# A change to a kernel

A Trainium2 kernel in raw Bass. Each change is traced through the code before it is run; then its result is given, and at the end why.

## The inputs

From the reference program:

~~~python
D_MODEL = 1024
BATCH = 1
SEQ = 256
DEPTH = 2
POOL_GROUPS = 4
POOL_GROUP_DIM = 64
POOL_WINDOWS = (2, 4, 8, 16)
POOL_DIM = POOL_GROUPS * POOL_GROUP_DIM
ATT_HEADS = 8
HEAD_DIM = 64
ATT_DIM = ATT_HEADS * HEAD_DIM
MOBA_BLOCK = 256
MOBA_TOPK = 3
MOBA_Q_CHUNK = 64
ROPE_THETA = 10000.0
SGU_GROUPS = 4
SGU_GROUP_DIM = 64
SGU_DIM = SGU_GROUPS * SGU_GROUP_DIM
SGU_CHUNK = 128
CONV_DIM = 256
CONV_WIDTH = 31
N_BRANCH = 4
FF_DIM = -(-8 * D_MODEL // (3 * 256)) * 256
IN_DIM = POOL_DIM + 3 * ATT_DIM + 2 * SGU_DIM + 2 * CONV_DIM
EPS = 1e-6
NEG = -1e30
kernel_name = 'hybrid_pool_moba_sgu_conv_gated_block'
_drawn_inputs = setup_inputs
def setup_inputs(seed: int = 0) -> dict:
    key = jax.random.key(seed)
    ks = jax.random.split(key, 32)
    L, D = DEPTH, D_MODEL
    def nrm(k, shape, scale):
        return jax.random.normal(k, shape, jnp.float32) * scale
    x = nrm(ks[0], (BATCH, SEQ, D), 1.0)
    positions = (jax.random.randint(ks[1], (BATCH, 1), 0, 1024) + jnp.arange(SEQ)[None, :]).astype(jnp.int32)
    return {
        'x': x,
        'positions': positions,
        'norm_mix_g': 1.0 + nrm(ks[2], (L, D), 0.05),
        'w_in': nrm(ks[3], (L, D, IN_DIM), D ** -0.5),
        'w_gate': nrm(ks[4], (L, D, N_BRANCH * D), D ** -0.5),
        'b_gate': nrm(ks[5], (L, N_BRANCH * D), 0.1),
        'pool_w': nrm(ks[6], (L, POOL_GROUPS, POOL_GROUP_DIM, POOL_GROUP_DIM), POOL_GROUP_DIM ** -0.5),
        'pool_scale': 1.0 + nrm(ks[7], (L, POOL_DIM), 0.1),
        'sgu_norm_g': 1.0 + nrm(ks[8], (L, SGU_DIM), 0.05),
        'sgu_norm_b': nrm(ks[9], (L, SGU_DIM), 0.02),
        'sgu_w': nrm(ks[10], (L, SGU_GROUPS, SGU_CHUNK, SGU_CHUNK), SGU_CHUNK ** -0.5),
        'sgu_b': 1.0 + nrm(ks[11], (L, SGU_GROUPS, SGU_CHUNK), 0.1),
        'conv_w': nrm(ks[12], (L, CONV_WIDTH, CONV_DIM), CONV_WIDTH ** -0.5),
        'conv_b': nrm(ks[13], (L, CONV_DIM), 0.02),
        'conv_norm_g': 1.0 + nrm(ks[14], (L, CONV_DIM), 0.05),
        'conv_norm_b': nrm(ks[15], (L, CONV_DIM), 0.02),
        'w_proj_a': nrm(ks[16], (L, POOL_DIM, D), POOL_DIM ** -0.5),
        'w_proj_b': nrm(ks[17], (L, ATT_DIM, D), ATT_DIM ** -0.5),
        'w_proj_c': nrm(ks[18], (L, SGU_DIM, D), SGU_DIM ** -0.5),
        'w_proj_d': nrm(ks[19], (L, CONV_DIM, D), CONV_DIM ** -0.5),
        'w_o': nrm(ks[20], (L, D, D), D ** -0.5),
        'norm_ffn_g': 1.0 + nrm(ks[21], (L, D), 0.05),
        'w_ffn_in': nrm(ks[22], (L, D, 2 * FF_DIM), D ** -0.5),
        'w_ffn_out': nrm(ks[23], (L, FF_DIM, D), FF_DIM ** -0.5),
        'final_norm_g': 1.0 + nrm(ks[24], (D,), 0.05),
    }
def setup_inputs(seed=0):
    import zlib
    import numpy as np
    out = dict(_drawn_inputs(seed))
    spreads = {}
    factors = {'sgu_norm_g': 3.877,
     'sgu_norm_b': 8.0,
     'conv_b': 3.351,
     'conv_norm_b': 6.914,
     'conv_norm_g': 3.013}
    for name, (base, spread) in spreads.items():
        noise = np.random.default_rng([zlib.crc32(name.encode()), seed]).standard_normal(out[name].shape)
        drawn = base * np.exp(spread * noise) if base else spread * noise
        out[name] = __import__('jax').numpy.asarray(drawn.astype(out[name].dtype))
    for name, factor in factors.items():
        out[name] = (out[name] * factor).astype(out[name].dtype)
    return out
~~~

## The kernel

This version passes the check below. Parts that the changes do not touch are left out, as marked.

~~~python
from contextlib import ExitStack
import numpy as np
import concourse.bass as bass
from concourse import mybir
ALU = mybir.AluOpType
ACT = mybir.ActivationFunctionType
AX = mybir.AxisListType
F32 = mybir.dt.float32
F32R = mybir.dt.float32r
BF16 = mybir.dt.bfloat16
I32 = mybir.dt.int32
P = 128
# ... lines 13 to 30 left out
U_GATE_D = U_PROJ_A + 5
U_WO = U_GATE_D + 4
U_FFN = U_WO + 4
# ... lines 34 to 36 left out
FF_ITERS = 4
U_LOOP = U_FFN + 2
U_TAIL = U_LOOP + 6 * FF_ITERS
J_TAIL = 1 + 2 * FF_ITERS
ORDER_A = (0, 1, 3, 2)
def gate_of(u):
    if U_GATE <= u < U_PROJ_A:
        i, dp = divmod(u - U_GATE, 4)
        return GATE_BRANCH[i], dp
    if U_GATE_D <= u < U_WO:
        return 3, u - U_GATE_D
    return None
LINE = 16
SLACK = 8 * LINE
def ffn_kind(u):
    if u < U_LOOP:
        return "GU"[u - U_FFN]
    return "O" if u == UNITS - 1 else "GUO"[(u - U_LOOP) % 3]
NARROW, NATURAL = (1, 7), (7, 1)
FFN_OUT = ((7, 5), (6, 6))
def home(l, u):
    if u >= U_FFN and ffn_kind(u) == "O":
        lines = FFN_OUT[l]
    elif u >= U_GATE or W_IN_UNITS[u][0] not in ("sgu_v", "v0", "v1"):
        lines = NARROW
    else:
        lines = NATURAL if W_IN_UNITS[u][0] == "sgu_v" else (0, 0)
    return LINE * lines[0], LINE * lines[1]
ATT = (10, 12, 14, 17)
SCORES_AT = (10, 10, 14, 14)
# ... lines 67 to 80 stand in the diff
BANKS = {b: bank_users(b) for b in range(4)}
FFN_FROM = [len(BANKS[b]) for b in range(4)]
for b in range(4):
    BANKS[b] += [f"ffn{j}" for j in range(b % 2, FF_STEPS, 2)]
# ... lines 85 to 91 stand in the diff
ACT_TAPS = {7: 4, 8: 4, 9: 2, 10: 2, 13: 3, 14: 2, 15: 3, 16: 4, 17: 3, 18: 4}
ROWS = {"pool_scale": (0, 2), "conv_b": (2, 2), "conv_norm_g": (4, 2), "conv_norm_b": (6, 2), "conv_w": (8, 62),
        "b_gate": (70, 32)}
N_ROWS = 102
DVE_CHAIN = 141
POOL_CHAIN_PER_LAYER = 10
TAIL_LINKS = 3
LAST_ORDER = (0, 2, 1, 3)
def spread_sum(l, n):
    return (l, n) != (0, 0)
FFN_BLOCKS = [tuple(range(32 * i // 24, 32 * (i + 1) // 24)) for i in range(24)]
ROWS_OUT = ((slice(0, 512),), (slice(0, 256), slice(256, 512)))
def build(nc, T, out, inv_freq, inv_count):
    L, D, IN_DIM = T["w_in"].shape
    S = T["x"].shape[1]
    FF = T["w_ffn_out"].shape[1]
    KT = D // P
    TT = S // P
    CW = T["conv_w"].shape[1]
    HP = 4
    SCALE = float(HEAD_DIM) ** -0.5
    assert FF == FF_STEPS * UC and UNITS % RING == 0 and U_LOOP % RING == 2
    with ExitStack() as ctx:
        def sb(name, shape, dt=F32):
            return ctx.enter_context(nc.sbuf_tensor(name, shape, dt))
        def sem(name):
            return ctx.enter_context(nc.semaphore(name))
        raw = [sb(f"raw{s}", [P, 8 * UC]) for s in range(RING)]
        w_hi = [sb(f"w_hi{s}", [P, 8 * UC + SLACK], F32R) for s in range(RING)]
        w_lo = [sb(f"w_lo{s}", [P, 8 * UC + SLACK], F32R) for s in range(RING)]
# ... lines 122 to 129 left out
        y_hi = sb("y_hi", [P, 10, S], F32R)
        y_lo = sb("y_lo", [P, 10, S], F32R)
# ... lines 132 to 146 left out
        prob_blocks = [[nc.dram_tensor(f"prob_blocks{l}{hp}", [P, 6 * P], F32).ap() for hp in range(HP)] for l in range(L)]
# ... lines 148 to 197 left out
        banks = ctx.enter_context(nc.psum_tensor("bank", [P, 8, 512], F32))
        bank = [banks[:, b, :] for b in range(8)]
# ... lines 200 to 205 left out
        bank_free = [sem(f"bank_free{b}") for b in range(8)]
# ... lines 207 to 251 left out
        pt_out = [sem(f"pt_out{hp}") for hp in range(HP)]
        pt_in = [sem(f"pt_in{hp}") for hp in range(HP)]
        pv_done = sem("pv_done")
        yhi_ready = sem("yhi_ready")
# ... lines 256 to 300 left out
        def free_at(l, b, what, after=False):
            return l * len(BANKS[b]) + (BANKS[b].index(what) + (2 if after else 1))
# ... lines 303 to 312 left out
        def low(b):
            return bank[b][:, :].rearrange("p (f s) -> p f s", f=2)
# ... lines 315 to 318 left out
        def first_turned(k):
            return low(1)[:, 0, :] if k == 1 else low(4 + k // 2)[:, k % 2, :]
# ... lines 321 to 357 left out
        def _(sp):
# ... lines 359 to 372 left out
            def move_blocks(l, hp):
                sp.wait_ge(blocks_turned, l * HP + hp + 1)
                sp.dma_start(prob_blocks[l][hp], turned[hp % 2]).then_inc(pt_out[hp], 16)
                sp.wait_ge(pt_out[hp], 16 * (l + 1))
                if hp == 1:
                    sp.wait_ge(s_done, (l + 1) * 2 * HP)
# ... lines 379 to 395 left out
            def ffn_load(l, kind, j, slot, use):
# ... lines 397 to 400 left out
                else:
                    load(l, slot, use, down(l, j), n=D)
# ... lines 403 to 422 left out
            for l in range(L):
                for u in range(U_FFN):
# ... lines 425 to 437 left out
                    elif gate_of(u):
                        branch, dp = gate_of(u)
                        load(l, slot, use, cols(T["w_gate"], l, branch * D + dp * UC))
                    elif u in (U_PROJ_A, U_PROJ_C, U_PROJ_D):
                        w = T["w_proj_" + {U_PROJ_A: "a", U_PROJ_C: "c", U_PROJ_D: "d"}[u]]
                        load(l, slot, use, w[l].rearrange("(k p) n -> p k n", p=P), n=D)
                    elif u < U_WO:
                        load(l, slot, use, T["w_proj_b"][l].rearrange("(j k p) n -> j p k n", p=P, k=2)[u - U_PROJ_B],
                             n=D)
                    else:
                        kh, c = divmod(u - U_WO, 2)
# ... lines 449 to 470 left out
        def _(pool):
# ... lines 472 to 510 left out
            for l in range(L):
# ... lines 512 to 544 left out
                for i in range(8):
                    dp = i % 4
                    b, which = (4 + dp, "C") if i < 4 else (dp, "B")
# ... lines 548 to 552 left out
        def _(act):
# ... lines 554 to 561 left out
            def copy(o, i):
                return nc.scalar.activation(o, i, ACT.Copy)
            def split(l, u, use=None):
                slot, use = u % RING, u // RING if use is None else use
                act.wait_ge(raw_full[slot], (l * USES + use + 1) * 16)
                act.wait_ge(w_used[slot], l * USES + use + 1)
                copy(split_parts(l, u, slot)[0], raw[slot][:, :]).then_inc(hi_ready[slot], 1)
# ... lines 569 to 579 left out
            def rms_copy():
                act.wait_ge(rms_done, 1)
                copy(rms_b[:, 0, :], bank[6][:, 0:S]).then_inc(bank_free[6], 1)
            def unit_done(l, u):
                act.wait_ge(w_used[u % RING], l * USES + (u // RING + 2))
            def evac(l, u):
                b = u % 4
                if u < 4:
                    unit_done(l, u)
                    copy(qk[:, 2 * u:2 * u + 2, :], low(b)).then_inc(bank_free[b], 1)
                elif u == 4:
                    unit_done(l, u)
                    act.wait_ge(diag_ready, l + 1)
                    for t in range(TT):
                        last = nc.scalar.activation(zv[:, t, :], low(b)[:, t, :], ACT.Gelu_apprx_tanh,
                                                    scale=rms_t[:, t:t + 1])
                    last.then_inc(bank_free[b], 1)
                elif u == 8:
                    unit_done(l, u)
                    for t in range(TT):
                        nc.scalar.activation(v_sb[:, t, :], bank[V_BANK[t]][:, :], ACT.Copy, scale=rms_t[:, t:t + 1])\
# ... lines 601 to 618 left out
                elif u == U_WO:
                    merged_hi(l, 3)
                elif u in (U_WO + 2, U_WO + 3):
                    if u == U_WO + 2:
# ... lines 623 to 631 left out
            def merged_hi(l, i):
                act.wait_ge(merged_ready, l * 4 + i + 1)
                copy(y_hi[:, 2 * i:2 * i + 2, :], gates[:, 2 * i:2 * i + 2, :]).then_inc(act_hi_ready, 1)
            def tables():
                act.wait_ge(angles_ready, 1)
                nc.scalar.activation(sin_r[:, 0, :], angles[:, 0, :], ACT.Sin)
                nc.scalar.activation(cos_r[:, 0, :], angles[:, 1, :], ACT.Sin).then_inc(table_ready, 1)
            def misc(l, u):
                if l == 0 and 1 <= u < 4:
                    keep_x(3 - u)
                if u == 1 and l > 0:
                    tables()
                if u == 4:
                    if l == 0:
                        act.wait_ge(par_done, 1)
                    else:
                        act.wait_ge(rows_turned, 16)
                    turned_rows = bank[6] if l == 0 else rows_t
                    r0, k = ROWS["conv_w"][0], ROWS["conv_w"][1] + ROWS["b_gate"][1]
                    if l == 0:
                        copy(gains[:, L * KT:2 * L * KT], bank[6][:, N_ROWS:N_ROWS + L * KT])
                    copy(par[:, 0:r0], turned_rows[:, 0:r0])
                    nc.scalar.activation(par[:, r0:r0 + k], turned_rows[:, r0:r0 + k], ACT.Copy, scale=0.5)
                    r0 = ROWS["conv_norm_g"][0]
                    nc.scalar.activation(half_cn[:, :], turned_rows[:, r0:r0 + 4], ACT.Copy, scale=0.5)\
                        .then_inc(bank_free[6], 1)
                    act.wait_ge(bank_free[6], free_at(l, 6, "par", True))
                if u == 3 and l == 0:
                    rms_copy()
                if u == FOLD_AT + 2:
                    act.wait_ge(yc_ready, l + 1)
                    copy(y_hi[:, 6:8, :], yc_f).then_inc(yhi_ready, 1)
                if u == POOL_AT:
                    for b in POOL_BANK:
# ... lines 666 to 673 stand in the diff
                    for i in range(2):
                        b = SCORE_BANK[hp] + i
                        scores = bank[b][:, 0:3 * P].rearrange("p (c b k) -> p c b k", c=3, k=32)
                        for q, cs in enumerate((slice(0, 1), slice(1, 3))):
                            c = 2 * q + i
                            last = nc.scalar.activation(head_blocks(probs, i)[:, cs, :, :], scores[:, cs, :, :], ACT.Exp,
                                                        scale=SCALE, bias=nmx[:, c:c + 1], accum_out=den[:, c:c + 1])
                        last.then_inc(bank_free[b], 1)
                if u - 1 in ATT:
                    hp = ATT.index(u - 1)
                    act.wait_ge(rden_ready, l * HP + hp + 1)
                    for i in range(2):
                        for q, cs in enumerate((slice(0, 1), slice(1, 3))):
                            c = 2 * q + i
                            o = head_blocks(probs, i)[:, cs, :, :]
                            last = nc.scalar.activation(o, o, ACT.Copy, scale=rden[:, c:c + 1])
                    last.then_inc(probs_ready, 1)
                if u == 23:
                    act.wait_ge(conv_in, 64 * (l + 1))
                    for f in range(2):
                        nc.scalar.activation(yd_f[:, f, :].rearrange("p (t a x) -> p t a x", t=TT, a=4),
                                             conv_t.rearrange("p (a f t x) -> p f t a x", a=4, f=2, t=TT)[:, f, :, :, :],
                                             ACT.Identity, scale=half_cn[:, f:f + 1], bias=half_cn[:, 2 + f:3 + f])\
                            .then_inc(yd_scaled, 1)
                    act.wait_ge(yd_scaled, 2 * (l + 1))
                    nc.scalar.activation(swish_t[:, :, :], yd_f[:, :, :], ACT.Tanh).then_inc(swish_ready, 1)
                if u == 24:
                    act.wait_ge(yd_ready, l + 1)
                    copy(y_hi[:, 8:10, :], yd_f[:, :, :]).then_inc(yhi_ready, 1)
                if u in ACT_TAPS:
# ... lines 704 to 713 left out
            def pool_out(l):
                act.wait_ge(pool_done, l + 1)
                for f in range(2):
                    c = ROWS["pool_scale"][0] + f
                    nc.scalar.activation(ya_f[:, f, :], bank[POOL_BANK[f]][:, 0:S], ACT.Copy, scale=par[:, c:c + 1])\
                        .then_inc(bank_free[POOL_BANK[f]], 1)
            def ffn_silu(l, odd, nth):
                act.wait_ge(bank_free[odd], l * len(BANKS[odd]) + (nth + (FFN_FROM[odd] + 2)))
                nc.scalar.activation(ff_g, ff_g, ACT.Silu).then_inc(silu_done, 1)
            def ffn_hi(l, odd, nth):
                b = 2 + odd
                act.wait_ge(bank_free[b], l * len(BANKS[b]) + (nth + (FFN_FROM[b] + 2)))
                copy(ff_hi[:, odd, :, :], ff_a).then_inc(ffhi_ready, 1)
            def quarter(u, i):
                act.wait_ge(quarter_in[u][i] if i < 3 else raw_full[u], 16)
                act.wait_ge(w_used[u], 1)
                copy(split_parts(0, u, u, UC)[0][:, 2 * i:2 * i + 2, :], kview(raw[u])[:, 2 * i:2 * i + 2, :])\
# ... lines 731 to 737 left out
            def first_rows():
                def w_row(k):
                    return copy(split_parts(0, 0, 0, UC)[0][:, k, :], kview(raw[0])[:, k, :])
# ... lines 741 to 748 left out
            def unit2_halves():
# ... lines 750 to 752 left out
                copy(hi[:, 0:4, :], kview(raw[2])[:, 0:4, :]).then_inc(half_hi, 1)
                act.wait_ge(raw_full[2], 16)
                copy(hi[:, 4:8, :], kview(raw[2])[:, 4:8, :]).then_inc(hi_ready[2], 1)
            act.wait_ge(pre_const, 4)
            copy(junk[:, 0, 0:1], ones[:, 0:1])
# ... lines 758 to 765 left out
            def keep_x(i):
                copy(x_res[:, 2 * i:2 * i + 2, :], low(4 + i)).then_inc(bank_free[4 + i], 1)
            def first_norm():
                for i in range(4):
                    act.wait_ge(act_lo_ready, i + 1)
                    nc.scalar.activation(sq[:, 2 * i:2 * i + 2, :], low(4 + i), ACT.Square).then_inc(sq_done, 1)
                keep_x(3)
            first_norm()
            for l in range(L):
                if l > 0:
                    split(l, 0)
                    split(l, 1)
# ... lines 778 to 781 left out
                    split(l, 2)
                for u in range(U_FFN):
# ... lines 784 to 788 left out
                    if not urgent:
                        split(l, u + 3)
                    evac(l, u)
                    misc(l, u)
                    if urgent:
                        split(l, u + 3)
                    if l == 0 and u == 3:
                        tables()
                split(l, U_FFN + 3)
                ffn_silu(l, 0, 0)
                ffn_hi(l, 0, 0)
                def ffn_unit(l, base_u, use0, it, c):
                    ahead = c + 2
                    split(l, base_u + ahead, use0 + ((base_u + ahead) // RING - base_u // RING))
# ... lines 803 to 812 left out
            def last_square(n):
# ... lines 814 to 818 left out
                nc.scalar.activation(junk[:, dp, :], bank[4 + dp][:, :], ACT.Square, accum_out=ssq[:, dp:dp + 1])\
                    .then_inc(ssq_ready, 1)
            def root(t):
                act.wait_ge(ssq_ready, 2 * t + 2)
                act.wait_ge(base_ready, t + 1)
                nc.scalar.activation(st[:, 4 + t:5 + t], ssq[:, 2 + t:3 + t], ACT.Sqrt, scale=1.0 / D,
# ... lines 825 to 841 left out
        def _(pe):
# ... lines 843 to 848 left out
            def bank_wait(l, b, what):
                pe.wait_ge(bank_free[b], free_at(l, b, what))
            def unit(l, u, b, a_hi=act_hi, a_lo=act_lo):
                slot = u % RING
                hi, lo = split_parts(l, u, slot, UC)
                for f in range(2):
                    fs = slice(f * P, f * P + P)
                    for k in range(KT):
                        last = mm3(low(b)[:, f, :], hi[:, k, fs], lo[:, k, fs], a_hi[:, k, :], a_lo[:, k, :],
                                   k == 0, k == KT - 1)
                last.then_inc(w_used[slot], 1)
            def unit_pair(l, u, b, ks, halves=range(2)):
                (hi, lo), a_hi, a_lo = split_parts(l, u, u % RING, UC), act_hi, act_lo
                for f in halves:
                    fs = slice(f * P, f * P + P)
                    for k in ks:
                        last = mm3(low(b)[:, f, :], hi[:, k, fs], lo[:, k, fs], a_hi[:, k, :], a_lo[:, k, :],
# ... lines 866 to 872 left out
            def unit_natural(l, u, b):
                slot = u % RING
                hi, lo = split_parts(l, u, slot, UC)
                for t in range(TT):
                    ts = slice(t * P, t * P + P)
                    for k in range(KT):
                        o = low(b)[:, t, :]
# ... lines 880 to 883 left out
            def unit_tokens(l, u, half, out_banks):
                slot = u % RING
                hi, lo = split_parts(l, u, slot, 512)
                for t in range(TT):
                    ts, o = slice(t * P, t * P + P), bank[out_banks[t]][:, :]
# ... lines 889 to 894 left out
            def unit_wo(l, u, kh, c):
                slot = u % RING
                hi, lo = split_parts(l, u, slot, 512)
                for f in range(4):
                    fs = slice(f * P, f * P + P)
                    for k in range(4):
                        kk = 4 * kh + k
                        last = mm3(low(2 * c + f // 2)[:, f % 2, :], hi[:, k, fs], lo[:, k, fs], y_hi[:, kk, :],
                                   y_lo[:, kk, :], kk == 0 and f % 2 == 0, kk == KT - 1, skip=True)
# ... lines 904 to 906 left out
            def last_rows(l, u, b0, in_hi, in_lo, first, last_k, done=None, order=range(4)):
                slot = u % RING
                hi, lo = split_parts(l, u, slot, D)
                for nth, dp in enumerate(order):
                    h, t = divmod(dp, 2)
                    ts, cs, o = slice(t * P, t * P + P), slice(512 * h, 512 * h + 512), bank[b0 + dp][:, :]
# ... lines 913 to 922 left out
            def unit_rows(l, u, b0, in_hi, in_lo, first, last_k, done=None, order=range(4), free=None):
                slot = u % RING
                hi, lo = split_parts(l, u, slot, D)
                for nth, dp in enumerate(order):
                    if free is not None:
                        bank_wait(free[0], b0 + dp, free[1])
                    for f in range(2):
                        fs = slice((2 * dp + f) * P, (2 * dp + f + 1) * P)
                        for k in range(2):
                            last = mm3(low(b0 + dp)[:, f, :], hi[:, k, fs], lo[:, k, fs], in_hi[:, k, :],
# ... lines 933 to 936 left out
            def norm_stat(l, n):
                b, what = (7, "stat1") if n == 0 else (4, "stat2")
                bank_wait(l, b, what)
                pe.wait_ge(ssum_ready, l * 2 + (n + 1))
                if spread_sum(l, n):
                    nc.tensor.matmul(bank[b][:, 0:S], ones[:, :], sq[:, 0, :], start=True, stop=True)\
                        .then_inc(stat_done, 1)
                    return
                for t in range(TT):
                    last = nc.tensor.matmul(bank[b][:, t:t + 1], sq[:, 0, t * P:t * P + P], ones[:, 0:1],
                                            start=True, stop=True)
                last.then_inc(stat_done, 1)
            def norm_rms():
                bank_wait(0, 6, "R1")
                pe.wait_ge(diag_ready, 1)
                for t in range(TT):
                    last = nc.tensor.matmul(bank[6][:, t * P:t * P + P], ones[:, :], diag[:, t, :], start=True, stop=True)
                last.then_inc(rms_done, 1)
            def turn_conv(l):
                bank_wait(l, 5, "cT1")
                pe.wait_ge(conv_tap, l * CW + CW)
                pe.wait_ge(conv_tap2, l * CW + CW)
                for t in range(TT):
                    for f in range(2):
                        last = nc.tensor.transpose(bank[5][:, t * 256 + f * P:t * 256 + (f + 1) * P],
                                                   conv_a[:, f, t * P:(t + 1) * P], ident[:, :])
                last.then_inc(ct1_done, 1)
            def misc(l, u):
                if u == 4 and l == 0:
                    pe.wait_ge(rows_in[0], 16 * len(ROWS))
                    bank_wait(0, 6, "par")
                    pe.wait_ge(ffn_gain_in, 16)
                    both = slice(0, N_ROWS + L * KT)
                    nc.tensor.transpose(bank[6][:, both], rows[both, :], ident[both, both])\
                        .then_inc(par_done, 1)
                if u == 1 + (l == 0):
                    norm_stat(l, 0)
                if u == 3 and l == 0:
                    norm_rms()
                for hp in [hp for hp in range(HP) if SCORES_AT[hp] == u]:
                    b = SCORE_BANK[hp]
                    if hp == 0:
                        pe.wait_ge(rope_ready, l * 4 + 4)
                    for i in range(2):
                        bank_wait(l, b + i, f"S{hp}")
                    for i in range(2):
                        h = slice(64 * i, 64 * i + 64)
                        nc.tensor.matmul(bank[b + i][:, 0:P], qk[h, hp, 0:P], qk[h, 4 + hp, 0:P], start=True,
                                         stop=False, skip_group_check=True)
                    for i in range(2):
                        h = slice(64 * i, 64 * i + 64)
                        nc.tensor.matmul(bank[b + i][:, P:3 * P], qk[h, hp, P:2 * P], qk[h, 4 + hp, :],
                                         start=False, stop=True, skip_group_check=True).then_inc(s_done, 1)
                if u == FOLD_AT:
                    bank_wait(l, FOLD_BANK, "F")
                    pe.wait_ge(vn_ready, l + 1)
                    if l == 0:
                        pe.wait_ge(mats_back, 16 * 4)
                    else:
                        pe.wait_ge(mats_turned, 16)
                    for g in range(4):
                        for t in range(TT):
                            c0 = (g // 2) * S + t * P
                            last = nc.tensor.matmul(bank[FOLD_BANK][64 * (g % 2):64 * (g % 2) + 64, c0:c0 + P],
                                                    zv[:, t, g * 64:(g + 1) * 64], wsT[:, g, :], start=True, stop=True)
# ... lines 1002 to 1011 stand in the diff
                        last = nc.tensor.matmul(o[:, P:S], v_sb[:, 1, c0:c0 + HEAD_DIM], keys[:, 2, :, :],
                                                start=False, stop=True, skip_group_check=True)
                    last.then_inc(pv_done, 1)
                if u == POOL_AT:
                    for b in POOL_BANK:
                        bank_wait(l, b, "pool")
                    pe.wait_ge(pooled_ready, l + 1)
                    for f in range(2):
                        for h in range(2):
                            r, c = slice(64 * (h ^ f), 64 * (h ^ f) + 64), slice(64 * h, 64 * h + 64)
                            last = nc.tensor.matmul(bank[POOL_BANK[f]][c, 0:S], pool_w[r, f, c], pooled[r, f, :],
                                                    start=True, stop=True)
                    last.then_inc(pool_done, 1)
                if u == 21:
                    turn_conv(l)
            def ffn_in(l, u, use, b, nth):
                slot = u % RING
                weights(l, slot, use)
                pe.wait_ge(bank_free[b], l * len(BANKS[b]) + (nth + (FFN_FROM[b] + 1)))
                unit(l, u, b)
            def ffn_out(l, u, use, even, j, first=False, last_unit=False):
                slot = u % RING
                weights(l, slot, use)
                pe.wait_ge(fflo_ready, l * FF_STEPS + (j + 1))
                if first:
                    for b in range(4, 8):
                        pe.wait_ge(bank_free[b], free_at(l, b, {4: "stat2"}.get(b, "D"), True))
                e, done = 0 if even else 1, ydp_done if last_unit else None
                if l < L - 1:
# ... lines 1041 to 1044 left out
            def proj(l, u):
                which, k0, b0, ready = {U_PROJ_A: ("A", 0, 0, 1), U_PROJ_C: ("C", 6, 4, 1), U_PROJ_B: ("B", 2, 0, 2),
                                        U_PROJ_B + 1: ("B", 4, 0, 2), U_PROJ_D: ("D", 8, 4, 3)}[u]
                pe.wait_ge(ylo_ready, l * 3 + ready)
                first, complete = u != U_PROJ_B + 1, u != U_PROJ_B
                unit_rows(l, u, b0, y_hi[:, k0:k0 + 2, :], y_lo[:, k0:k0 + 2, :], first, complete,
                          done=pj_done if complete and which != "D" else None,
                          order=ORDER_A if which == "A" else range(4), free=(l, which) if first else None)
            def warm(n):
                for _ in range(n):
                    nc.tensor.matmul(bank[3][:, 0:P], zeros[:, :], zeros[:, :], start=True, stop=True)
            def first_x(i):
                pe.wait_ge(x_in[i], 16)
                for f in (1, 0):
                    for t in range(TT):
                        k = 2 * i + f
                        last = nc.tensor.transpose(low(4 + i)[:, f, t * P:(t + 1) * P], x_nat[:, t, k * P:(k + 1) * P],
# ... lines 1062 to 1078 left out
            nc.tensor.transpose(bank[0][:, 0:L * KT], gain_rows[0:L * KT, :], ident[0:L * KT, 0:L * KT])\
# ... lines 1080 to 1101 left out
            for l in range(L):
                for u in range(U_WO):
# ... lines 1104 to 1106 left out
                    if u == 7:
                        for t in range(TT):
                            bank_wait(l, V_BANK[t], f"unit{7 + t}")
                    elif u != 8 and (u < U_PROJ_A or u >= U_GATE_D):
                        bank_wait(l, u % 4, f"unit{u}")
# ... lines 1112 to 1122 left out
                for j in range(4):
                    u, (kh, c) = U_WO + j, divmod(j, 2)
# ... lines 1125 to 1162 left out
        def _(dve):
# ... lines 1164 to 1188 left out
            def split(l, u, use=None):
                slot, use = u % RING, u // RING if use is None else use
                hi, lo = split_parts(l, u, slot)
                dve.wait_ge(hi_ready[slot], l * USES + use + 1)
                V.tensor_tensor(lo, raw[slot][:, :], hi.bitcast(F32), ALU.subtract).then_inc(lo_ready[slot], 1)
            def x_update(l, n, i):
                xv = x_res[:, 2 * i:2 * i + 2, :]
                if n == 0:
                    V.tensor_tensor(xv, low(4 + i), xv, ALU.add).then_inc(x_ready, 1)
                else:
                    V.scalar_tensor_tensor(xv, low(i), 0.5, xv, ALU.mult, ALU.add).then_inc(x_ready, 1)
# ... lines 1200 to 1217 left out
            def norm_scale(l, n):
                b, what = (7, "stat1") if n == 0 else (4, "stat2")
                dve.wait_ge(stat_done, l * 2 + (n + 1))
                if spread_sum(l, n):
                    v, tmp, bits = sq[:, 2, :], sq[:, 3, :], sq[:, 4, :].bitcast(I32)
                    V.tensor_scalar(v, bank[b][:, 0:S], 1.0 / D, EPS, ALU.mult, ALU.add).then_inc(bank_free[b], 1)
# ... lines 1224 to 1232 left out
                V.tensor_scalar(st[:, 0:2], bank[b][:, 0:2], 1.0 / D, EPS, ALU.mult, ALU.add).then_inc(bank_free[b], 1)
# ... lines 1234 to 1238 left out
            def scaled(out, b, l):
                return V.tensor_tensor(out, low(b), rms_b[:, :, :].to_broadcast([P, 2, S]), ALU.mult)
            def unit_done(l, u):
                dve.wait_ge(w_used[u % RING], l * USES + (u // RING + 2))
            def lo_of(o_lo, src, o_hi, count, l):
                dve.wait_ge(yhi_ready, l * 7 + count)
                return V.tensor_tensor(o_lo, src, o_hi.bitcast(F32), ALU.subtract)
# ... lines 1246 to 1258 left out
            def misc(l, u):
                if u - 2 in ATT:
                    hp = ATT.index(u - 2)
                    dve.wait_ge(probs_ready, l * HP + hp + 1)
                    if l and hp == 0:
                        dve.wait_ge(conv_out, 16 * l)
                    if l or hp > 1:
                        dve.wait_ge(pt_out[(hp + 2) % HP], 16 * (l + (hp > 1)))
# ... lines 1267 to 1272 left out
                        dve.wait_ge(table_ready, l + 1)
                        link(l, V.tensor_tensor(cos_r[:, :, :], cos_r[:, :, :], rms_b[:, :, :], ALU.mult))
                        link(l, V.tensor_tensor(sin_r[:, :, :], sin_r[:, :, :], rms_b[:, :, :], ALU.mult))
                    r, dst = swapped[:, 2 * i:2 * i + 2, :], qk[:, 2 * i:2 * i + 2, :]
                    dve.wait_ge(swap_in[i], l * 64 + 64)
                    V.tensor_tensor(r, r, sin_r[:, :, :].to_broadcast([P, 2, S]), ALU.mult)
                    link(l, V.tensor_tensor(dst, dst, cos_r[:, :, :].to_broadcast([P, 2, S]), ALU.mult))
                    V.tensor_tensor(dst, dst, r, ALU.add).then_inc(rope_ready, 1)
                if u == 5:
                    unit_done(l, 5)
                    scaled(glu_t[:, :, :], 1, l).then_inc(bank_free[1], 1)
                if u == 6:
                    dve.wait_ge(glu_ready, l + 1)
                    link(l, V.scalar_tensor_tensor(glu_t[:, :, :], glu_t[:, :, :], 1.0,
                                                   rms_b[:, :, :].to_broadcast([P, 2, S]), ALU.add, ALU.mult))
                    unit_done(l, 6)
                    V.tensor_tensor(conv_h[:, :, 32:32 + S], glu_t[:, :, :], low(2), ALU.mult)\
                        .then_inc(bank_free[2], 1)
                    dve.wait_ge(bank_free[2], free_at(l, 2, "unit6", True))
                if u == 9:
                    unit_done(l, 9)
                    scaled(zu, 1, l).then_inc(bank_free[1], 1)
                if u == 10:
                    unit_done(l, 10)
                    scaled(xa[:, :, PAD:PAD + S], 2, l).then_inc(bank_free[2], 1)
                if u - 1 in ATT:
                    hp = ATT.index(u - 1)
                    for i in range(2):
                        b = SCORE_BANK[hp] + i
                        dve.wait_ge(bank_free[b], free_at(l, b, f"S{hp}", True))
# ... lines 1303 to 1308 stand in the diff
                        link(l, V.bn_stats(bn6[:, t, :], zv[:, t, :]))
                        V.memset(st[:, 14:15], 0.0)
                        link(l, V.bn_aggr(mv[:, t, :], bn6[:, t, :]))
                    link(l, V.tensor_scalar(st[:, 8:10], mv[:, :, 1], EPS, None, ALU.add))
                    rsqrt(l, st[:, 10:12], st[:, 8:10], st[:, 12:14], ist[:, 2:4])
                    for t in range(TT):
                        link(l, V.tensor_scalar(zv[:, t, :], zv[:, t, :], mv[:, t, 0:1], st[:, 10 + t:11 + t],
                                                ALU.subtract, ALU.mult))
                    dve.wait_ge(mats_seen, l + 1)
                    link(l, V.tensor_tensor(zv[:, :, :], zv[:, :, :],
                                            ln_g[:, :].unsqueeze(1).to_broadcast([P, TT, 256]), ALU.mult))
                    V.tensor_tensor(zv[:, :, :], zv[:, :, :],
                                    ln_b[:, :].unsqueeze(1).to_broadcast([P, TT, 256]), ALU.add).then_inc(vn_ready, 1)
                if u == FOLD_AT:
                    dve.wait_ge(f_done, l + 1)
                    for f in range(2):
                        last = V.tensor_tensor(yc_f[:, f, :].rearrange("p (t s) -> p t s", t=TT),
                                               bank[FOLD_BANK][:, f * S:(f + 1) * S].rearrange("p (t s) -> p t s", t=TT),
                                               sgu_bias[:, f:f + 1, :].to_broadcast([P, TT, P]), ALU.add)
                    last.then_inc(bank_free[FOLD_BANK], 1)
                if u in ATT:
                    hp = ATT.index(u)
                    dve.wait_ge(s_done, l * 2 * HP + 2 * hp + 2)
                    b = SCORE_BANK[hp]
                    own = banks[:, b:b + 2, :].rearrange("p b (q k) -> p b q k", q=2)[:, :, :, 0:P]
                    link(l, V.tensor_tensor(own, own, causal[:, :].unsqueeze(1).unsqueeze(1).to_broadcast([P, 2, 2, P]),
                                            ALU.add))
                    V.tensor_reduce(mx[:, 0:2], banks[:, b:b + 2, 0:P], AX.X, ALU.max)
                    link(l, V.tensor_reduce(mx[:, 2:4], banks[:, b:b + 2, P:3 * P], AX.X, ALU.max))
                    V.tensor_scalar(nmx[:, :], mx[:, :], -SCALE, None, ALU.mult).then_inc(nmx_ready, 1)
# ... lines 1339 to 1341 left out
                    V.tensor_tensor(yc_f, yc_f, zu[:, :, :], ALU.mult).then_inc(yc_ready, 1)
                if u == FOLD_AT + 3:
                    lo_of(y_lo[:, 6:8, :], yc_f, y_hi[:, 6:8, :], 1, l)
                if u == POOL_AT + 1:
                    lo_of(y_lo[:, 0:2, :], ya_f, y_hi[:, 0:2, :], 2, l).then_inc(ylo_ready, 1)
                    dve.wait_ge(ylo_ready, l * 3 + 1)
                    dve.sem_inc(params_free, 1)
                if u == 21:
                    dve.wait_ge(ct1_done, l + 1)
                    nat = bank[5][:, :].rearrange("p (t c) -> p t c", t=TT)
                    for t in range(TT):
                        link(l, V.bn_stats(bn6[:, t, :], nat[:, t, :]))
                        V.memset(st[:, 14:15], 0.0)
                        link(l, V.bn_aggr(mv[:, t, :], bn6[:, t, :]))
                    link(l, V.tensor_scalar(st[:, 8:10], mv[:, :, 1], EPS, None, ALU.add))
                    rsqrt(l, st[:, 10:12], st[:, 8:10], st[:, 12:14], ist[:, 2:4])
                    for t in range(TT):
                        last = V.tensor_scalar(conv_q.rearrange("p (q f t x) -> p t f q x", q=4, f=2, t=TT)[:, t, :, :, :],
                                               nat[:, t, :].rearrange("p (f q x) -> p f q x", f=2, q=4),
                                               mv[:, t, 0:1], st[:, 10 + t:11 + t], ALU.subtract, ALU.mult)
                    last.then_inc(bank_free[5], 1)
                    dve.wait_ge(bank_free[5], free_at(l, 5, "cT1", True))
                    dve.wait_ge(pt_in[2], 16 * PT_DMAS * (l + 1))
                    V.transpose(conv_turned, conv_q).then_inc(conv_turned_ready, 1)
                if u == 24:
                    dve.wait_ge(swish_ready, l + 1)
                    V.scalar_tensor_tensor(yd_f[:, :, :], swish_t[:, :, :], 1.0, yd_f[:, :, :], ALU.add, ALU.mult)\
                        .then_inc(yd_ready, 1)
                if u == 25:
                    lo_of(y_lo[:, 8:10, :], yd_f[:, :, :], y_hi[:, 8:10, :], 7, l).then_inc(ylo_ready, 1)
# ... lines 1372 to 1380 stand in the diff
            def gate_in(l, u):
                branch, dp = gate_of(u)
                k = branch * KT + 2 * dp
                unit_done(l, u)
                scaled(gates[:, k:k + 2, :], u % 4, l).then_inc(bank_free[u % 4], 1)
            def gated(which, dp, b, o):
                k = {"A": 0, "B": 1, "C": 2, "D": 3}[which] * KT + 2 * dp
                return V.scalar_tensor_tensor(o, gates[:, k:k + 2, :], 1.0, low(b), ALU.add, ALU.mult)
            def merge(l, u):
                if u in (U_PROJ_A, U_PROJ_C, U_PROJ_B + 1):
                    nth, which, b0 = {U_PROJ_A: (0, "A", 0), U_PROJ_C: (1, "C", 4), U_PROJ_B + 1: (2, "B", 0)}[u]
                    if which == "A":
                        dve.wait_ge(gate_ready, l * 16 + 12)
                    for i, dp in enumerate(ORDER_A if which == "A" else range(4)):
                        if i < 3:
                            dve.wait_ge(pj_done, l * 9 + (3 * nth + i + 1))
                        else:
                            unit_done(l, u)
                        b, m = b0 + dp, gates[:, 2 * dp:2 * dp + 2, :]
                        tmp = mtmp[:, dp % 2, :].rearrange("p (f s) -> p f s", f=2)
                        if which == "A":
                            gated(which, dp, b, m).then_inc(bank_free[b], 1)
                        else:
                            i = 4 * (nth - 1) + dp
                            if i >= 1:
                                dve.wait_ge(madd_done, l * 8 + i)
                            gated(which, dp, b, tmp).then_inc(bank_free[b], 1)
                if U_GATE_D <= u < U_WO:
                    i = u - U_GATE_D
# ... lines 1410 to 1413 left out
                if u == U_WO:
                    merged_lo(l, 3)
                if u == U_WO + 2:
# ... lines 1417 to 1422 left out
                if u == U_WO + 3:
                    dve.wait_ge(tile_done, l * 2 + 2)
                    x_update(l, 1, 2)
                    split(l, u + 2)
# ... lines 1427 to 1432 left out
            def merge_d(l, i):
# ... lines 1434 to 1436 left out
                gated("D", i, b, g).then_inc(bank_free[b], 1)
                dve.wait_ge(bank_free[b], free_at(l, b, "D", True))
                V.tensor_tensor(m, m, g, ALU.add).then_inc(merged_ready, 1)
            def merged_lo(l, i):
                dve.wait_ge(act_hi_ready, l * 12 + (4 + i + 1))
                ks = slice(2 * i, 2 * i + 2)
                V.tensor_tensor(y_lo[:, ks, :], gates[:, ks, :], y_hi[:, ks, :].bitcast(F32), ALU.subtract)\
# ... lines 1444 to 1447 left out
            def ffn_up(l, slot, use, odd, j):
# ... lines 1449 to 1452 left out
                V.tensor_tensor(ff_a, ff_g, low(2 + odd), ALU.mult).then_inc(bank_free[2 + odd], 1)
# ... lines 1454 to 1470 left out
            def add_x(l, u, t):
                dve.wait_ge(w_used[u % RING], l * USES + (u // RING + 2))
                dve.wait_ge(x_turned, 16 * TT)
                for h in range(2):
                    o = bank[4 + 2 * h + t][:, :]
                    V.tensor_tensor(o, o, x_nat[:, t, 512 * h:512 * h + 512], ALU.add).then_inc(x_added, 1)
            dve.wait_ge(pre_pe, 1)
            V.tensor_copy(gains[:, 0:L * KT], bank[0][:, 0:L * KT]).then_inc(gains_ready, 1)
# ... lines 1479 to 1542 left out
                    chain(V.scalar_tensor_tensor(angles[:, :, :], turns, -c, rest, ALU.mult, ALU.add))
                    rest = angles[:, :, :]
                chain(V.tensor_scalar(angles[:, 0, :], angles[:, 0, :], 3.1415925, -3.1415925, ALU.min, ALU.max))
                chain(V.tensor_scalar(angles[:, 1, :], angles[:, 1, :], 0.5 * np.pi, 3.1415925, ALU.add, ALU.min))
                V.tensor_scalar(angles[:, 1, :], angles[:, 1, :], -3.1415925, None, ALU.max).then_inc(angles_ready, 1)
            unit2_halves()
            for i in range(1, 4):
                square_sum(0, 0, i)
            for l in range(L):
                if l > 0:
                    split(l, 0)
                    for i in range(4):
                        y_wait(l, i)
                        x_update(l, 0, i)
                        if i >= 1:
                            xg_lo(l, 0, i - 1)
                    xg_lo(l, 0, 3)
                    split(l, 1)
                    for i in range(1, 4):
                        square_sum(l, 0, i)
                    split(l, 2)
                for u in range(U_FFN):
                    if u == 1:
                        norm_scale(l, 0)
                    if l == 0 and u == 2:
                        position_steps()
                    if l == 0 and u == 3:
                        reduce_angles()
                    if l == 0 and u == 4:
                        dve.wait_ge(tri_ready, 1)
# ... lines 1573 to 1579 stand in the diff
                split(l, U_FFN + 3)
                ffn_up(l, (U_FFN + 1) % RING, (U_FFN + 1) // RING, 0, 0)
                ffn_lo(l, True, 0)
                def ffn_unit(l, base_u, use0, it, c):
                    ahead = c + 2
                    split(l, base_u + ahead, use0 + ((base_u + ahead) // RING - base_u // RING))
                    use, slot = use0 + ((base_u + c) // RING - base_u // RING), (base_u + c) % RING
                    j = it * 2 + (c // 3 + 1)
                    if c % 3 == 0:
                        ffn_gate(l, slot, use, 1 - c // 3)
                    if c % 3 == 1:
                        ffn_up(l, slot, use, 1 - c // 3, j)
                    if c % 3 == 2:
                        ffn_lo(l, c == 5, j)
                if l < L - 1:
                    dve.wait_ge(rows_in[l + 1], 16 * len(ROWS))
                    dve.wait_ge(tri_ready, l + 2)
                    dve.wait_ge(f_done, l + 1)
                else:
                    dve.wait_ge(x_ready, x_at(l, 1, 3))
                for it in range(FF_ITERS):
                    for c in range(6):
                        ffn_unit(l, U_LOOP, it * 2 + U_LOOP // RING, it, c)
                        for n_block in FFN_BLOCKS[6 * it + c]:
                            if l < L - 1:
                                turn_params(n_block)
                            else:
                                turn_x(n_block)
                for c in range(5):
                    if l == L - 1 and c % 3 == 0:
# ... lines 1610 to 1616 left out
            def by_gain(t):
                dve.wait_ge(ssq_ready, 2 * t + 1)
                V.tensor_tensor(quarter_of(o_nat, t), bank[4 + t][:, :], g_fin[:, 0:512], ALU.mult)\
                    .then_inc(times_g, 1)
            def base(t):
                V.tensor_scalar(st[:, t:t + 1], ssq[:, t:t + 1], 1.0 / D, EPS, ALU.mult, ALU.add).then_inc(base_ready, 1)
            def newton(t):
# ... lines 1624 to 1626 left out
                V.scalar_tensor_tensor(v, ssq[:, 2 + t:3 + t], 1.0 / D, st[:, t:t + 1], ALU.mult, ALU.add)
# ... lines 1628 to 1631 left out
            def rows_out(t):
                for cs in ROWS_OUT[t]:
                    V.scalar_tensor_tensor(quarter_of(o_nat, 2 + t)[:, cs], bank[6 + t][:, cs], st[:, 2 + t:3 + t],
# ... lines 1635 to 1647 left out
def kernel(**inputs):
# ... lines 1649 to 1654 left out
    for name in _INS:
        a = _np.ascontiguousarray(inputs[name])
        arrays[f"in_{name}"] = a
        T[name] = nc.dram_tensor(f"in_{name}", a.shape, _mybir.dt.from_np(a.dtype), kind="ExternalInput").ap()
    S = inputs["x"].shape[1]
# ... lines 1660 to 1674 left out
~~~

## The check

Each version is built for the chip and then run in the instruction-level simulator with its race detector on. The run must end, and the outputs must be finite and agree with the reference within bounds. A version can fail by a data race, a semaphore race, a deadlock, NaN or inf, wrong values, a read of memory that it has not written, or a refusal by the build. The simulator fills memory that was never written with NaN and refuses most reads of bytes that still belong to an earlier tile.

## Change 1, to the kernel above

~~~diff
--- before.py
+++ after.py
@@ -67,14 +67,14 @@
 SCORE_BANK = (4, 6, 4, 6)
 FOLD_BANK = 0
 PV_AT = 21
-PV_BANK = (3, 7, 4, 6)
+PV_BANK = (7, 7, 4, 6)
+PV_HALF = (0, 1, 0, 0)
 PT_DMAS = 4
 FOLD_AT, POOL_AT, POOL_BANK = 10, 14, (1, 0)
 def bank_users(b):
     if b >= 4:
         return []
     users = [(u, f"unit{u}") for u in range(U_PROJ_A) if u % 4 == b]
-    users += [(PV_AT, f"PV{hp}") for hp in range(4) if PV_BANK[hp] == b]
     users += [(POOL_AT, "pool")] if b in POOL_BANK else []
     users += [(FOLD_AT, "F")] if b == FOLD_BANK else []
     return [what for _, what in sorted(users)] + ["A", "B", f"unit{U_GATE_D + b}"]
@@ -85,7 +85,7 @@
 BANKS[4] = ["S0", "S2", "PV2", "C", "D", "stat2"]
 BANKS[5] = ["S0", "S2", "cT1", "C", "D"]
 BANKS[6] = ["R1", "par", "S1", "S3", "PV3", "C", "D"]
-BANKS[7] = ["stat1", "S1", "S3", "PV1", "C", "D"]
+BANKS[7] = ["stat1", "S1", "S3", "PV01", "C", "D"]
 TAPS = {7: 1, 9: 1, 11: 2, 12: 1, 13: 3, 14: 1, 15: 4, 16: 3, 17: 3, 18: 4, 19: 4, 20: 4}
 POOL_TAPS_FIRST = 8
 CONV_BUFS = 4
@@ -666,8 +666,8 @@
                         act.wait_ge(bank_free[b], free_at(l, b, "pool", True))
                     copy(y_hi[:, 0:2, :], ya_f).then_inc(yhi_ready, 1)
                 for hp in range(HP) if u == PV_AT else ():
-                    act.wait_ge(pv_done, l * HP + hp + 1)
-                    copy(y_hi[:, 2 + hp, :], bank[PV_BANK[hp]][:, 0:S]).then_inc(yhi_ready, 1)
+                    act.wait_ge(pv_done, l * HP + max(hp, 1) + 1)
+                    copy(y_hi[:, 2 + hp, :], low(PV_BANK[hp])[:, PV_HALF[hp], :]).then_inc(yhi_ready, 1)
                 if u in ATT:
                     hp = ATT.index(u)
                     act.wait_ge(nmx_ready, l * HP + hp + 1)
@@ -1002,10 +1002,11 @@
                     last.then_inc(f_done, 1)
                 for hp in range(HP) if u == PV_AT else ():
                     b = PV_BANK[hp]
-                    bank_wait(l, b, f"PV{hp}")
+                    if hp != 1:
+                        bank_wait(l, b, "PV01" if hp == 0 else f"PV{hp}")
                     pe.wait_ge(pt_in[hp], 16 * PT_DMAS * (l + 1))
                     for i in range(2):
-                        o = bank[b][64 * i:64 * i + 64, :]
+                        o = low(b)[64 * i:64 * i + 64, PV_HALF[hp], :]
                         keys, c0 = head_blocks(probsT[hp], i), (2 * hp + i) * HEAD_DIM
                         nc.tensor.matmul(o[:, 0:S], v_sb[:, 0, c0:c0 + HEAD_DIM], keys[:, 0:2, :, :],
                                          start=True, stop=False, skip_group_check=True)
@@ -1303,6 +1304,8 @@
                     V.reciprocal(rden[:, :], den[:, :]).then_inc(rden_ready, 1)
                 if gate_of(u) and u < U_PROJ_A:
                     gate_in(l, u)
+                if u == PV_AT + 1:
+                    split(l, PV_AT + 3)
                 if u == 8:
                     dve.wait_ge(bank_free[0], free_at(l, 0, "unit4", True))
                     for t in range(TT):
@@ -1372,9 +1375,11 @@
                 if u in TAPS:
                     w0 = sum(TAPS[v] for v in TAPS if v < u)
                     conv_taps(l, w0, w0 + TAPS[u])
-                for hp in {PV_AT: (0,), PV_AT + 1: (1, 2, 3)}.get(u, ()):
+                for hp in range(HP) if u == PV_AT + 1 else ():
                     b = PV_BANK[hp]
-                    lo_of(y_lo[:, 2 + hp, :], bank[b][:, 0:S], y_hi[:, 2 + hp, :], 3 + hp, l).then_inc(bank_free[b], 1)
+                    last = lo_of(y_lo[:, 2 + hp, :], low(b)[:, PV_HALF[hp], :], y_hi[:, 2 + hp, :], 3 + hp, l)
+                    if hp > 0:
+                        last.then_inc(bank_free[b], 1)
                     if hp == HP - 1:
                         dve.wait_ge(bank_free[b], free_at(l, b, f"PV{hp}", True))
                         dve.sem_inc(ylo_ready, 1)
@@ -1573,7 +1578,7 @@
                         V.transpose(mat_turns, ws_nat[:, :, :].rearrange("p g s -> p (g s)")).then_inc(mats_blocked, 1)
                     misc(l, u)
                     merge(l, u)
-                    if u != U_WO + 2:
+                    if u not in (PV_AT, U_WO + 2):
                         split(l, u + 3)
                 norm_scale(l, 1)
                 ffn_gate(l, U_FFN % RING, U_FFN // RING, 0)
~~~

### Trace

1. The hunks, in order.
   - `PV_BANK` becomes (7, 7, 4, 6) and `PV_HALF` = (0, 1, 0, 0) is new. The PV users leave `bank_users`, so bank 3 loses "PV0".
   - `BANKS[7]`: "PV1" becomes "PV01".
   - ACT `misc`: the wait becomes `pv_done` >= `l * HP + max(hp, 1) + 1`, and the copy reads half `PV_HALF[hp]` of the bank.
   - PE `misc`: hp 1 has no bank wait, and the output is `low(b)[64 * i:64 * i + 64, PV_HALF[hp], :]`.
   - DVE `misc`: `split(l, 24)` is added at u = 22.
   - DVE: all four `lo_of` calls run at u = 22, and hp 0 no longer increments a bank semaphore.
   - DVE loop: the split at the end of u = 21 is dropped.

2. Constants. IN_DIM is 2816, eleven columns of 256, so the gates start at 11 and twelve gate units give `U_PROJ_A` = 23. Then `U_GATE_D` = 28, `U_WO` = 32, `U_FFN` = 36, `U_LOOP` = 38. FF is 2816, so there are 11 steps of three units and UNITS = 36 + 33 = 69. The assert `UNITS % RING == 0 and U_LOOP % RING == 2` fits RING = 3. Unit 24 uses slot 0, as unit 21 does.

3. Bank 3 counts. The users are now unit3, unit7, unit11, unit15, unit19, A, B, unit31 and the FFN steps. PV0's only increment was the DVE `lo_of` for hp 0, and it is gone along with its entry. `FFN_FROM` and `free_at` use the list's length, so later waits shift with it. PE's "A" wait now follows unit19's increment, made by `gate_in(19)`. The count agrees in both layers.

4. Bank 7 counts. The list is stat1, S1, S3, PV01, C, D: six users, as before. For PV01 only hp 1 increments (`if hp > 0: last.then_inc(bank_free[b], 1)`). In layer 0, PE waits for index 3 + 1 = 4 before hp 0, reached once the exponentials of S3 release bank 7. "C" waits for 5, reached by hp 1's increment. In layer 1 these are 10 and 11. Banks 4 and 6 get one increment each, from hp 2 and hp 3.

5. Does the second PV group harm the first? hp 0 writes columns 0:256 of bank 7 on partitions 0-63, then on 64-127, each with a start matmul over `o[:, 0:S]` and a continuation over `o[:, P:S]`. hp 1 does the same in columns 256:512. Its start clears the written bits of the whole bank in those quadrants. The Trainium skill's PSUM page says only bits are cleared, not data, and both hp 0 groups have had their stop matmul by then. Nothing adds to half 0 afterwards. The output is 64 by 256 fp32 within one bank, and `low` is `p (f s) -> p f s` with f = 2, so the shape is legal.

6. hp 1 has no bank wait. The other engines must be off bank 7. hp 0's wait covered S3's readers, and ACT's first PV read needs `pv_done` >= 2, i.e. hp 1's last matmul. For hp = 0, 1, 2, 3 the layer 0 thresholds are 2, 2, 3, 4. So ACT does not read bank 7 during PE's writes. PE then writes banks 4 and 6 while ACT reads bank 7.

7. DVE reads. hp 0 waits `yhi_ready` >= 3, hp 1 >= 4, hp 2 >= 5, hp 3 >= 6. ACT's increments are 1 (fold), 2 (pool), 3 to 6 (PV), 7 at u = 24. The counts fit, and `y_hi` is written before each subtraction reads it.

8. Suspicion: can DVE's hp 0 read of bank 7 meet ACT's hp 1 copy out of bank 7? `yhi_ready` >= 3 shows only that ACT's hp 0 copy finished. ACT then copies half 1 of the same bank on the same partitions. The PSUM page of the Trainium skill counts a ScalarE read against a VectorE read of one bank and quadrant as a collision, whatever the columns. The hp 0 wait alone does not exclude it.

9. Other edges come first on DVE's queue. At u = 22, `gate_in` waits for unit 22, which PE runs after all the PV matmuls of u = 21. That unit is 2 x 8 groups of `mm3`, far longer than two 256-column copies, but this is time and not an order. Next, `split(l, PV_AT + 3)` waits on `hi_ready[0]` from ACT's `split(l, 24)`. ACT issues it at u = 21 either before `misc` (`if not urgent`) or after it (`if urgent`). In the second case ACT's four PV copies precede that split in a strict FIFO, and DVE's wait orders the reads. The lines that define `urgent` (784 to 788) are left out. Delaying DVE's split past `gate_in(22)` makes sense when ACT's half arrives late, after the PV copies, but that is inference.

10. Deadlock through the delayed split? PE needs unit 24 only after unit 23. Unit 22 lives in slot 1 and was split at u = 19. Unit 25's split still follows at the end of u = 22. Before `split(l, 24)` DVE waits only for unit 22. PE reaches unit 22 after PV, whose `pt_in[3]` depends on SP.

11. Could SP be stuck loading unit 27 before it moves hp 3's blocks? In the former order DVE's split of 24 already followed `dve.wait_ge(ct1_done, l + 1)`, and `turn_conv` stands after PV in PE's `misc`. So that split already came after `pt_in[3]`, and the new edge adds only unit 22, whose weights are earlier. If ACT is urgent at 21, its PV copies need only PE's matmuls. No cycle is visible.

12. Slot 0's lo buffer: DVE overwrites it after `hi_ready[0]`, which ACT raises only after `w_used[0]` covers unit 21. Exactly one split of unit 24 remains, since `u not in (PV_AT, U_WO + 2)` drops the old one. The hi and lo counts keep their sequence.

13. Release of bank 7 to PE's "C": hp 0's read has no increment, but hp 1's operation follows it on DVE's in-order queue. ACT's copies are ordered through `yhi_ready` >= 4. `ylo_ready` is raised after the wait on bank 6's PV3 increment, with the other three low parts ahead of it on the same queue. The reads have legal engines and memory: one PSUM input, output in SBUF.

14. Weighing. Counts, halves, written bits and the split move close. The riskiest access is `lo_of` for hp 0 on bank 7 against ACT's hp 1 copy. If ACT's split of 24 comes after its `misc`, the `hi_ready[0]` wait inside `split(l, PV_AT + 3)` closes it; otherwise only time keeps them apart, and a bank conflict would be the failure. The forecast is a pass, with that conflict as the main risk.

Verdict before the run: it passes the check (chance of passing: 70 in 100).

### Result

The version failed with a data race.

~~~text
PsumBankConflict: PSUM bank conflict (core 0): DVE READ(bank) and the earlier Activation READ(bank) both use PSUM bank 7, partitions 0-31, and nothing orders them: the earlier instruction is Activation instruction #159 and engine DVE is only synchronized with Activation instructions through #158.
Prior Instruction I-1240 : ACT Activation wait:S[pv_done]>=2 out=[dt.float32r@y_hi_set+768:[[2560, 128], [1, 256]]] in=[dt.float32@bank_set+3840:[[4096, 128], [1, 256]], 0, 1, 0] func=ActivationFunctionType.Copy  update:S[yhi_ready]++1
Current Instruction I-8088 : DVE TensorTensor wait:S[yhi_ready]>=3 out=[dt.float32r@y_lo_set+512:[[2560, 128], [1, 256]]] in=[dt.float32@bank_set+3584:[[4096, 128], [1, 256]], dt.float32@y_hi_set+512:[[2560, 128], [1, 256]]] op=AluOpType.subtract 
~~~

## Trying a fix

Step 8 found it: DVE's hp 0 `lo_of`, with `yhi_ready` >= 3, is ordered behind Activation only through #158, while #159 is ACT's hp 1 copy from bank 7. The read needs count 4. Waiting there orders both halves directly, whatever the position of ACT's split.

~~~diff
--- before.py
+++ after.py
@@ -1378,5 +1378,5 @@
                 for hp in range(HP) if u == PV_AT + 1 else ():
                     b = PV_BANK[hp]
-                    last = lo_of(y_lo[:, 2 + hp, :], low(b)[:, PV_HALF[hp], :], y_hi[:, 2 + hp, :], 3 + hp, l)
+                    last = lo_of(y_lo[:, 2 + hp, :], low(b)[:, PV_HALF[hp], :], y_hi[:, 2 + hp, :], 3 + max(hp, 1), l)
                     if hp > 0:
                         last.then_inc(bank_free[b], 1)
~~~

For hp 0 to 3 the counts become 4, 4, 5, 6, so ACT has left bank 7 before DVE reads either half. ACT's hp 1 copy waits only for `pv_done` >= 2, which hp 0's copy needs too, so no wait cycle is added. Increments and bank counts stay as they are. The remaining risk is a fault that this conflict hid, perhaps in the moved split or the later release of bank 7; it looks small. Chance of passing: 90 in 100.

The patched version passed the check.

The pass confirms that count 4 removes the reported conflict and that no other fault showed; the patched version was not run on a chip. The patch cures the fault: DVE's hp 0 subtraction now follows ACT's hp 1 copy, and the overlap it gives up is the illegal one. The halves of bank 7, the moved split and the single release of "PV01" all stay, though no run tested those hunks alone.

## Why change 1 failed

The deciding rule, from the Trainium skill's PSUM page, is that two engines must be kept apart by bank and quadrant, reads against reads included, whatever the columns. Before the change PV0 lay in bank 3 and PV1 in bank 7, so a wait for each result's own copy was enough.

A chip has no such order either. The PSUM page says overlapping ACT and VectorE reads raise `PSUM_COLLISION` and mostly return wrong data. Whether these two would overlap in time, with unit 22 before the DVE read, is not run.

The trace in hindsight. Step 8 found the exact pair and the right rule. Step 9 then let it go: it rested the order on `hi_ready[0]` from ACT's `split(l, 24)`, which helps only if ACT issues that split after its PV copies. The trace marked this as conditional, but leaned towards it on the inference that delaying DVE's split "makes sense" if ACT's half comes late. The message refutes it: those earlier waits left DVE unsynchronized with the hp 1 copy.

Of the printed waits that DVE makes at u = 22 before that read, `unit_done` for unit 22 follows PE and not ACT's copies, and `hi_ready[0]` follows ACT's `split(l, 24)`, whose place at u = 21 depends on the unprinted `urgent`. The same diff raised ACT's side to `max(hp, 1)` because the bank is shared, while DVE's side kept `3 + hp`. The patched version gives DVE's side the same form.

Step 14 named the risk but turned an unproved order into a forecast of a pass.

To carry over. When two results are moved into halves of one PSUM bank, check that every access of one engine is ordered before or after every access of another engine to the same bank and quadrant, whichever half each names. Count an incidental edge only if the code shows that it orders those two accesses.
